# A change to a kernel

A Trainium2 kernel in Tile for eight cores. Each change is traced through the code before it is run; then its result is given, and at the end why.

## The inputs

From the reference program:

~~~python
D_MODEL = 1024
BATCH = 1
SEQ = 512
DEPTH = 2
GRID_W = 64
ROPE_THETA = 10000.0
EPS = 1e-6
Q_BLOCK = 128
MLA_HEADS = 8
MLA_Q_LORA = 256
MLA_KV_LORA = 128
MLA_NOPE = 64
MLA_ROPE = 32
MLA_V = 64
MLA_QK = MLA_NOPE + MLA_ROPE
GQA_HEADS = 8
GQA_KV_HEADS = 2
GQA_HEAD_DIM = 64
POOL_WINDOWS = (2, 4, 8, 16)
POOL_GROUPS = 4
POOL_GROUP = 128
POOL_WIDTH = POOL_GROUPS * POOL_GROUP
N_BRANCH = 3
MLA_OUT = MLA_HEADS * MLA_V
GQA_OUT = GQA_HEADS * GQA_HEAD_DIM
D_FF = 2816
CONV_W = 3
IN_SIZES = (MLA_Q_LORA, MLA_KV_LORA, MLA_ROPE,
            GQA_HEADS * GQA_HEAD_DIM, GQA_KV_HEADS * GQA_HEAD_DIM, GQA_KV_HEADS * GQA_HEAD_DIM,
            POOL_WIDTH, N_BRANCH * D_MODEL)
IN_WIDTH = (MLA_Q_LORA + MLA_KV_LORA + MLA_ROPE
            + (GQA_HEADS + 2 * GQA_KV_HEADS) * GQA_HEAD_DIM
            + POOL_WIDTH + N_BRANCH * D_MODEL)
kernel_name = 'hybrid_mla_gqa_pool_convffn_encoder'
~~~

The reference program's inputs, by name, type and shape, before any split over the cores:

~~~text
x: bfloat16 [1, 512, 1024]
attn_norm_g: bfloat16 [2, 1024]
w_in: bfloat16 [2, 1024, 4768]
mla_q_norm_g: bfloat16 [2, 256]
mla_w_uq: bfloat16 [2, 256, 768]
mla_kv_norm_g: bfloat16 [2, 128]
mla_w_ukv: bfloat16 [2, 128, 1024]
mla_q_head_g: bfloat16 [2, 96]
mla_k_head_g: bfloat16 [2, 96]
gqa_q_head_g: bfloat16 [2, 64]
gqa_k_head_g: bfloat16 [2, 64]
pool_w: bfloat16 [2, 4, 128, 128]
pool_scale: bfloat16 [2, 512]
w_branch_mla: bfloat16 [2, 512, 1024]
w_branch_gqa: bfloat16 [2, 512, 1024]
w_branch_pool: bfloat16 [2, 512, 1024]
w_out: bfloat16 [2, 1024, 1024]
ffn_norm_g: bfloat16 [2, 1024]
ffn_w_up: bfloat16 [2, 1024, 5632]
ffn_conv_w: bfloat16 [2, 3, 5632]
ffn_conv_b: bfloat16 [2, 5632]
ffn_w_down: bfloat16 [2, 2816, 1024]
~~~

## The kernel

This version passes the check below. Parts that the changes do not touch are left out, as marked.

~~~python
import numpy as np
import ml_dtypes
import concourse.bass as bass
from concourse import mybir
F32 = mybir.dt.float32
F32R = mybir.dt.float32r
F16 = mybir.dt.float16
BF = mybir.dt.bfloat16
AF = mybir.ActivationFunctionType
OP = mybir.AluOpType
EPS = 1e-6
ALL = [list(range(8))]
AXES = ("core_a", "core_b", "hbm")
S = 512
LNEXP = "natural_log_exp_and_others"
def input_shard_spec():
    return {
        "mla_w_uq": (None, None, AXES),
        "mla_w_ukv": (None, None, AXES),
        "pool_w": (None, ("core_a", "core_b"), None, "hbm"),
        "pool_scale": (None, AXES),
        "w_branch_mla": (None, None, AXES),
        "w_branch_gqa": (None, None, AXES),
        "w_branch_pool": (None, None, AXES),
        "w_out": (None, None, AXES),
        "ffn_w_down": (None, None, AXES),
    }
def _tables(rot):
    n_axis = rot // 4
    t = np.arange(S)
    inv = 10000.0 ** (-np.arange(n_axis, dtype=np.float64) / n_axis)
    ang = np.concatenate([(t // 64)[:, None] * inv, (t % 64)[:, None] * inv], axis=-1)
    return np.cos(ang).T.astype(np.float32), np.sin(ang).T.astype(np.float32)
def _swap(rot, base, n):
    m = np.zeros((n, n), np.float32)
    h = rot // 2
    for d in range(h):
        m[base + h + d, base + d] = -1.0
        m[base + d, base + h + d] = 1.0
    return m
def _mix():
    out = np.zeros((4, S, S), np.float32)
    for g, w in enumerate((2, 4, 8, 16)):
        for t in range(S):
            lo, hi = max(t - w // 2, 0), min(t + w - w // 2, S)
            out[g, lo:hi, t] = 1.0 / (hi - lo)
        out[g] -= np.eye(S, dtype=np.float32)
    return out.astype(np.float16)
NF, NH = 17, 13
MOVED = ({'addk': 'POOL', 'rowM3': 'DVE', 'rowM0': 'DVE', 'vM': 'ACT', 'rowG1': 'DVE', 'rowM2': 'DVE', 'rowM1': 'DVE', 'addq': 'POOL', 'zc': 'ACT', 'sqq1': 'DVE'}, {'vM': 'ACT', 'raw': 'DVE', 'zc': 'ACT', 'vG': 'ACT', 'rowM3': 'DVE', 'addq': 'POOL', 'addk': 'POOL', 'rowM2': 'DVE'})
ORDER = (
    "B0 rx B1 A0 lat gvt A1 vtr P0 raw vG sqg t1 rotg sqc kps t2 ssg ssc add ln_rsg P1 sqq1 sqq0 ln_rsc qps rsg pi "
    "g00 rsc kG g01 z qsq g02 kall g03 qraw ssq qG zc t1q ksq rotq t1k rotk ln_rsq SG2 t2q ssk SG1 rsq t2k y addq "
    "ln_rsk mxG2 rsk SG0 mxG1 g10 addk yT SG3 mxG0 g11 g20 g04 nmG2 nmG0 nmG1 g21 vt mrG1 mrG0 mrG2 g22 rowG0 rowG1 "
    "g12 kM rowG2 vtr2 TG1 vM qM TG0 xG1 TG2 g23 mxG3 xG0 SM3 SM0 xG2 nmG3 mxM3 SM2 pvG0 mrG3 mxM2 pvG1 rowG3 SM1 "
    "lnG0 mxM0 pvG2 rcG0 TG3 mxM1 g24 xG3 g05 g25 nmM2 nmM1 nmM0 g06 nmM3 oG0 mrM0 pvG3 rowM0 mrM1 mrM2 mrM3 lnG1 "
    "g26 rowM1 rowM2 TM0 rcG1 rowM3 TM1 xM0 TM2 oG1 TM3 xM1 g27 pvM0 xM2 gx2 g07 xM3 pvM1 gx0 pvM2 lnM0 g13 rcM0 "
    "pvM3 g14 oM0 lnM1 g15 rcM1 g16 g17 oM1 gx1 ",
    "B0 xh0 ssx A0 ln_rx rx P0 g10 g00 xh1 B1 A1 lat gvt P1 sqg raw ssg t1 rotg pi ln_rsg vtr g01 g11 t2 vG kps sqc "
    "g02 add g20 rsg g03 ssc g04 kG ln_rsc sqq0 qps qG g21 rsc z g22 qsq sqq1 g12 kall SG0 qraw SG1 vt g23 ksq rotk "
    "t1q t1k rotq zc g24 ssk t2k g25 ln_rsk g13 t2q ssq addk rsk mxG1 vtr2 SG3 ln_rsq mxG0 y addq vM kM rsq g14 "
    "nmG0 nmG1 yT SG2 mxG3 mrG0 mrG1 g15 rowG0 qM g26 rowG1 g16 TG0 nmG3 mxG2 SM0 xG0 SM1 mxM0 mrG3 SM2 rowG3 TG1 "
    "mxM2 SM3 xG1 TG3 nmM0 pvG0 nmM2 mxM1 xG3 mrM0 pvG1 g27 rowM0 nmG2 nmM1 mxM3 mrM2 lnG0 mrG2 mrM1 g17 rowG2 g05 "
    "rowM2 rcG0 TM0 nmM3 gx1 rowM1 TG2 xM0 mrM3 TM1 oG0 TM2 xG2 rowM3 pvM0 gx2 xM1 TM3 pvG2 xM2 g06 pvM1 xM3 pvG3 "
    "lnM0 g07 lnG1 pvM2 gx0 rcM0 pvM3 rcG1 oM0 lnM1 oG1 rcM1 oM1 ",
)
HS = (slice(0, 256), slice(256, 512))
NOSYNC = mybir.DependencyInfo(mybir.DependencyClass.NoSync, mybir.DependencyReason.DATA)
SYNC = mybir.DependencyInfo(mybir.DependencyClass.Sync, mybir.DependencyReason.DATA)
def kernel(tc, ins, outs):
    nc = tc.nc
    out = outs[0]
    V, A, PE, G, SP = nc.vector, nc.scalar, nc.tensor, nc.gpsimd, nc.sync
# ... lines 74 to 78 left out
    consts32 = {
# ... lines 80 to 83 left out
        "tg": np.stack([np.tile(cosg, (4, 1)), np.tile(sing, (4, 1))], axis=1),
# ... lines 85 to 96 left out
    ):
        class Pin:
            def __getattr__(self, f):
                return lambda *a, **k: tc.keep_in_program_order(getattr(G, f)(*a, **k))
        pin = Pin()
        def psum(dt=F32, shape=(128, 512)):
            return pp.tile(list(shape), dt, tag="mm", name="mm")
        def tmp(dt=F32, name="t", p=128):
            wide = dt in (F32, F32R)
            return tp.tile([p, 512], dt, tag="f" if wide else "h", bufs=NF if wide else NH, name=name)
        def act(o, i, f, **k):
            return A.activation(o, i, f, **k)
        idb = wp.tile([128, 128], BF, name="idb")
        A.dma_start(out=idb[:], in_=idb_d[:, :])
        xt = [ap_.tile([128, 2, 1024], BF, name=f"xt{h}", tag=f"eO{h}") for h in range(2)]
        for b in range(4):
            SP.dma_start(out=xt[b // 2][:, b % 2, :], in_=ins["x"][0, b * 128:(b + 1) * 128, :])
        ga = wp.tile([128, 8], BF, name="ga")
        A.dma_start(out=ga[:], in_=ins["attn_norm_g"][0].rearrange("(p j) -> p j", j=8))
        A.preload_act_table_set(LNEXP)
        W = [{}, {}]
        win = ins["w_in"]
        PIECES = (
# ... lines 120 to 124 left out
        def load_win(l, groups):
            src = win[l].rearrange("(p j) c -> p j c", j=8)
            ds = []
            for g in groups:
                precise = g < 2
                W[l]["in", g] = t = wp.tile([128, 8, 128], F32R if precise else BF, name=f"win{l}_{g}", tag=f"win{g}")
                for o, s, n in PIECES[g]:
                    ds.append((G if precise else SP).dma_start(out=t[:, :, o:o + n], in_=src[:, :, bass.ds(s, n)]))
            return ds
        load_win(0, (0, 1))
        def const(shape, dt, val, name):
            t = wp.tile(shape, dt, name=name)
            V.memset(t[:], val)
            return t
# ... lines 139 to 141 left out
        onesf = const([128, 128], F32, 1.0, "onesf")
        vG = const([128, 4, 128], F16, 1.0, "vG")
        vM = const([128, 4, 128], F16, 1.0, "vM")
        qG, kG, qM, kM, kall = (wp.tile([128, 512], F32R, name=n) for n in ("qG", "kG", "qM", "kM", "kall"))
        V.tensor_copy(kG[64:65], onesf[64:65, 0:1].to_broadcast([1, 512]))
        V.tensor_copy(kM[96:97], onesf[96:97, 0:1].to_broadcast([1, 512]))
        def rconst(shape, val, name):
            t = wp.tile(shape, F32R, name=name)
            V.tensor_scalar_mul(t[:], onesf[:shape[0], :shape[1]], val)
            return t
# ... lines 152 to 154 left out
        gaf = wp.tile([128, 8], F32, name="gaf")
        V.tensor_copy(gaf[:], ga[:])
        def gains(l):
            t = wp.tile([128, 9], BF, name=f"gains{l}")
            V.memset(t[:], 0.0)
            def col(c, a, n, p0=0):
                SP.dma_start(out=t[p0:p0 + n, c:c + 1], in_=a.rearrange("(p o) -> p o", o=1))
# ... lines 162 to 172 left out
        def load_up_proj(l):
            w = W[l]
            w["uqb"] = t = wp.tile([128, 2, 96], BF, name=f"uqb{l}")
            SP.dma_start(out=t[:], in_=ins["mla_w_uq"][l].rearrange("(p j) c -> p j c", j=2))
            w["ukvb"] = t = wp.tile([128, 128], BF, name=f"ukvb{l}")
            SP.dma_start(out=t[:], in_=ins["mla_w_ukv"][l])
            w["pw"] = t = wp.tile([128, 64], BF, name=f"pw{l}")
            SP.dma_start(out=t[:], in_=ins["pool_w"][l, 0])
        def prep(l):
            w = W[l]
            w["g"] = g = wp.tile([128, 9], F32, name=f"gainsf{l}")
            V.tensor_copy(g[:], w["gb"][:])
            w["uq"] = wp.tile([128, 2, 96], F32R, name=f"uq{l}")
            for j in range(2):
                V.tensor_scalar_mul(w["uq"][:, j, :], w["uqb"][:, j, :], g[:, 3 + j:4 + j])
            w["ukv"] = wp.tile([128, 128], F32R, name=f"ukv{l}")
            V.tensor_scalar_mul(w["ukv"][:], w["ukvb"][:], g[:, 5:6])
            w["Rk"] = wp.tile([96, 96], F32R, name=f"Rk{l}")
            V.tensor_scalar_mul(w["Rk"][:], Rm, g[:96, 2:3])
        def load_late(l, after=None):
            w = W[l]
            ds = []
            for k in ("pool", "gqa", "mla"):
                w[k] = t = wp.tile([128, 4, 128], BF, name=f"wb{k}{l}")
                ds.append(SP.dma_start(out=t[:], in_=ins[f"w_branch_{k}"][l].rearrange("(p j) c -> p j c", j=4)))
            w["out"] = t = wp.tile([128, 8, 128], BF, name=f"wo{l}")
            ds.append(SP.dma_start(out=t[:], in_=ins["w_out"][l].rearrange("(p j) c -> p j c", j=8)))
            w["cwb"] = cw = wp.tile([8, 352], BF, name=f"cw{l}")
            for h in range(2):
                ds.append(SP.dma_start(out=cw[4 * h:4 * h + 3, :], in_=ins["ffn_conv_w"][l, :, bass.ds(2816 * h + pid * 352, 352)]))
                ds.append(SP.dma_start(out=cw[4 * h + 3:4 * h + 4, :], in_=ins["ffn_conv_b"][l:l + 1, bass.ds(2816 * h + pid * 352, 352)]))
            return ds
        def prep_conv(l):
            w = W[l]
            w["cw"] = wp.tile([128, 3, 8], F32, name=f"cwt{l}")
            cps = psum(BF, (128, 3, 8))
            for i in range(3):
                n = 128 if i < 2 else 96
                PE.transpose(cps[:n, i, :], w["cwb"][:, 128 * i:128 * i + n], idb[:8, :8])
                V.tensor_copy(w["cw"][:n, i, :], cps[:n, i, :])
        def load_ffn(l):
            w = W[l]
            w["up"] = t = wp.tile([128, 8, 704], BF, name=f"up{l}", tag="up")
            usrc = ins["ffn_w_up"][l].rearrange("(p j) c -> p j c", j=8)
            ds = [SP.dma_start(out=t[:, :, 352 * h:352 * h + 352], in_=usrc[:, :, bass.ds(2816 * h + pid * 352, 352)]) for h in range(2)]
            w["down"] = t = wp.tile([128, 22, 128], BF, name=f"dn{l}", tag="dn")
            dsrc = ins["ffn_w_down"][l].rearrange("(r f) c -> r f c", f=352)
            for i in range(3):
                j = 8 if i < 2 else 6
                for r in range(8):
                    ds.append(SP.dma_start(out=t[16 * r:16 * r + 16, 8 * i:8 * i + j, :], in_=dsrc[r, 128 * i:128 * i + 16 * j, :].rearrange("(p j) c -> p j c", j=j)))
            return ds
        def behind(ds, i):
            for d in ds:
                tc.add_manual_dep(d.ins, i.ins.name, SYNC, reason="load after")
# ... lines 228 to 231 left out
        idh = wp.tile([128, 128], F16, name="idh")
        SP.dma_start(out=idh[:], in_=idh_d[:, :])
        tg = wp.tile([128, 2, 512], F32, name="tg")
        SP.dma_start(out=tg[:], in_=dram["tg"][:, :, :])
        load_win(0, (2,))
        tm = wp.tile([96, 2, 512], F32, name="tm")
        SP.dma_start(out=tm[:], in_=dram["tm"][:, :, :])
        mix = wp.tile([128, 4, 512], F16, name="mix")
        xo = ap_.tile([128, 4, 128], BF, name="xo")
        def load_first():
            return load_win(0, (3,)) + [
                SP.dma_start(out=mix[:], in_=mix_d[bass.ds(pid // 2, 1), :, :].rearrange("o (a p) t -> p (o a) t", p=128)),
            ] + load_win(0, (4, 5)) + [
                SP.dma_start(out=xo[:], in_=ins["x"][0, :, bass.ds(pid * 128, 128)].rearrange("(a p) c -> p a c", p=128)),
            ]
        def rstd(ssq, n, scale, bias, dt=F32, name="rs"):
            ln = tmp(name="ln")
            act(ln[:n], ssq, AF.Ln, scale=scale, bias=bias[:n, 0:1])
            r = tmp(dt, name)
            act(r[:n], ln[:n], AF.Exp, scale=-0.5)
            return r
        xa = [ap_.tile([128, 8, 256], F32R, name=f"xa{h}", tag=f"xa{h}") for h in range(2)]
        idr = wp.tile([128, 128], F32R, name="idr")
        V.tensor_copy(idr[:], idb[:])
        ssc = wp.tile([128, 4], F32, name="ssc")
        for b in range(4):
            junk = tp.tile([128, 1024], BF, tag="f", bufs=NF, name="junk")
            act(junk[:], xt[b // 2][:, b % 2, :], AF.Square, accum_out=ssc[:, b:b + 1])
        for j in range(8):
            tps = psum(BF)
            for b in range(4):
                PE.transpose(tps[:, 128 * b:128 * b + 128], xt[b // 2][:, b % 2, :].rearrange("t (p j) -> t j p", j=8)[:, j, :], idb[:])
            for h in range(2):
                if j < 5:
                    V.tensor_scalar_mul(xa[h][:, j, :], tps[:, HS[h]], gaf[:, j:j + 1])
                else:
                    act(xa[h][:, j, :], tps[:, HS[h]], AF.Identity, scale=gaf[:, j:j + 1])
        sscb = tmp(F32R, "sscb").rearrange("p (b c) -> p b c", b=4)
        sqs = psum()
        for b in range(4):
            V.tensor_scalar_mul(sscb[:, b, :], onesf[:], ssc[:, b:b + 1])
            PE.matmul(sqs[:, 128 * b:128 * b + 128], sscb[:, b, :], idr[:], start=True, stop=True, skip_group_check=True)
        srow = tmp(F32R, "srow", 1)
        V.tensor_copy(srow[:], sqs[0:1, :])
        rx = rstd(sqs[:], 128, 1.0 / 1024, eps1, name="rx")
        nrow = 1
        R_ = wp.tile([128, 352], F32R, name="swr")
        V.tensor_copy(R_[:], sw)
        Rg, Rm, blk = R_[:, 0:128], R_[:96, 128:224], R_[:, 224:352]
        x32 = None
        def own_slice():
            tps = psum(BF)
            for b in range(4):
                PE.transpose(tps[:, 128 * b:128 * b + 128], xo[:, b, :], idb[:])
            x = tp.tile([128, 512], F32, tag="x32", name="x32", bufs=2)
            V.tensor_copy(x[:], tps[:])
            return x
        def last_on_pool():
            return next(i for i in reversed(nc.cur_bb.bb.instructions) if i.engine == mybir.EngineType.Pool)
        def warm(n):
            p = psum()
            for _ in range(n):
                PE.matmul(p[:], ones_b[:], mix[:, 0, :], start=True, stop=True, skip_group_check=True)
        PAT = dict(repeat="R (p j) c -> S (R p) j c", sizes=dict(p=16))
        def gather(dsts_srcs):
            with tc.collective(replica_groups=ALL, shared_outs=[d for d, _, _ in dsts_srcs], sems=len(dsts_srcs)) as cc:
                ns = [cc.remote_dma_broadcast_einops(d, s, remote_sem=cc.sems[i], **p) for i, (d, s, p) in enumerate(dsts_srcs)]
                for i, (d, _, _) in enumerate(dsts_srcs):
                    cc.wait_inc(cc.sems[i], ns[i], acquire=[d])
        for l in range(2):
            w = W[l]
            D = {}
            E = {}
            moved = MOVED[l]
            def engine(name, usual):
                return {"POOL": pin, "DVE": V, "ACT": A}[moved.get(name, usual)]
            def copy(name, usual, o, i, scale=None):
                e = engine(name, usual)
                if e is A:
                    act(o, i, AF.Copy) if scale is None else act(o, i, AF.Identity, scale=scale)
                elif scale is None:
                    e.tensor_copy(o, i)
                else:
                    e.tensor_scalar_mul(o, i, scale)
            def op(name):
                def add(f):
                    E[name] = f
                    return f
                return add
            def at(name, f):
                E[name] = f
            def t(name, dt=F32, p=128):
                D[name] = r = tmp(dt, name, p)
                return r
            xh = [ap_.tile([128, 8, 256], F16, name=f"xh{h}", tag=f"xh{h}") for h in range(2)]
            oT = ap_.tile([128, 512], F16, name="oT")
            D["eP"], D["eG"] = (ap_.tile([128, 8, 512], F16, name=k, tag=f"eH{i}")[:, 0:4] for i, k in enumerate(("eP", "eG")))
            D["eM"] = ap_.tile([128, 6, 512], F16, name="eM", tag="eH2").rearrange("p j c -> p (j c)")[:, :2048].rearrange("p (h j c) -> p h j c", h=2, j=4)
            cq = ap_.tile([128, 2, 512], F32R, name="cq")
            def proj(key, g, h, js):
                src = xa if g < 2 else xh
                if key not in D:
                    D[key] = psum()
                for j in js:
                    PE.matmul(D[key][:, HS[h]], w["in", g][:, j, :], src[h][:, j, :], start=(j == 0), stop=(j == 7), skip_group_check=True)
            for h in range(2):
                at(f"B{h}", lambda h=h: proj("B", 0, h, range(8)))
                at(f"A{h}", lambda h=h: proj("A", 1, h, range(8)))
                at(f"P{h}", lambda h=h: proj("P", 2, h, range(8)))
                at(f"xh{h}", lambda h=h: pin.tensor_copy(xh[h][:], xa[h][:]))
            for b in range(3):
                for i in range(8):
                    at(f"g{b}{i}", lambda b=b, i=i: proj(f"g{b}", 3 + b, i // 4, range(2 * (i % 4), 2 * (i % 4) + 2)))
                @op(f"gx{b}")
                def _(b=b):
                    V.tensor_mul(t(f"gx{b}", F16)[:], D[f"g{b}"][:], D["rx"][:])
            def root(name, src, n, scale, bias):
                at("ln_" + name, lambda: act(t("ln_" + name)[:n], D[src][:n], AF.Ln, scale=scale, bias=bias[:n, 0:1]))
                at(name, lambda: act(t(name)[:n], D["ln_" + name][:n], AF.Exp, scale=-0.5))
            def mm(key, *pairs, n=128):
                def f():
                    D[key] = psum()
                    for i, (a, b) in enumerate(pairs):
                        a, b = (D[v][:] if isinstance(v, str) else v() if callable(v) else v for v in (a, b))
                        PE.matmul(D[key][:n], a, b, start=(i == 0), stop=(i == len(pairs) - 1))
                at(key, f)
            def add(name, a, b, n):
                at(name, lambda: engine(name, "DVE").tensor_add(D[a][:n], D[a][:n], D[b][:n]))
            if l == 1:
# ... lines 361 to 365 left out
            def _():
                V.tensor_mul(t("lat", F32R, 52)[:], D["B"][0:52], D["rx"][0:52])
                lat, ckv = D["lat"], t("ckv", F32R)
                with tc.collective(replica_groups=ALL, shared_outs=[cq[:], ckv[:], kall[64:96]], sems=3) as cc:
                    rows_ = dict(repeat="R p c -> S (R p) c")
                    n0 = cc.remote_dma_broadcast_einops(ckv[:], lat[32:48], remote_sem=cc.sems[0], **rows_)
                    n1 = cc.remote_dma_broadcast_einops(kall[64:96], lat[48:52], remote_sem=cc.sems[1], **rows_)
                    n2 = cc.remote_dma_broadcast_einops(cq[:], lat[0:32], remote_sem=cc.sems[2], **PAT)
                    cc.wait_inc(cc.sems[0], n0, acquire=[ckv[:]])
                    cc.wait_inc(cc.sems[1], n1, acquire=[kall[64:96]])
                    cc.wait_inc(cc.sems[2], n2, acquire=[cq[:]])
                if l == 0:
                    prep(0)
            at("gvt", lambda: V.tensor_mul(t("gvt", F16)[64:128], D["B"][64:128], D["rx"][64:128]))
            def vt(key, src):
                D[key] = psum(F16, (128, 4, 64))
                for b in range(4):
                    PE.transpose(D[key][:, b, :], D[src][64:128, 128 * b:128 * b + 128], idh[64:128, 64:128])
# ... lines 384 to 393 left out
            at("qG", lambda: V.tensor_mul(qG[0:64], D["t2"][0:64], D["rsg"][0:64]))
            at("kG", lambda: V.tensor_mul(kG[0:64], D["t2"][64:128], D["rsg"][64:128]))
            @op("sqc")
            def _():
                i = act(t("sqc", F32R)[:], D["ckv"][:], AF.Square)
                behind((load_first() if l == 0 else []) + load_late(l) + load_ffn(l), i)
                if l == 0:
                    gains(1)
                    load_up_proj(1)
# ... lines 403 to 412 left out
            root("rsk", "ssk", 96, 1.0 / 96, eps1)
            at("t1k", lambda: V.scalar_tensor_tensor(t("t1k")[:96], kall[:96], w["g"][:96, 2:3], tm[:, 0, :], op0=OP.mult, op1=OP.mult))
            at("t2k", lambda: V.tensor_mul(t("t2k")[:96], D["rotk"][:96], tm[:, 1, :]))
            add("addk", "t2k", "t1k", 96)
            at("kM", lambda: V.tensor_mul(kM[:96], D["t2k"][:96], D["rsk"][:96]))
            for j in range(2):
                at(f"sqq{j}", lambda j=j: engine(f"sqq{j}", "POOL").tensor_mul(t(f"sqq{j}", F32R)[:], cq[:, j, :], cq[:, j, :]))
            mm("qps", *((lambda j=j: w["uq"][:, j, :], cq[:, j, :]) for j in range(2)), n=96)
            at("qraw", lambda: copy("qraw", "ACT", t("qraw", F32R)[:96], D["qps"][:96], w["g"][:96, 1:2]))
            at("qsq", lambda: act(t("qsq", F32R)[:96], D["qps"][:96], AF.Square))
            at("t1q", lambda: engine("t1q", "POOL").tensor_mul(t("t1q")[:96], D["qraw"][:96], tm[:, 0, :]))
            mm("rotq", (Rm, lambda: D["qraw"][:96]), n=96)
            mm("ssq", (e_q[:], "sqq0"), (e_q[:], "sqq1"), (ones_r[:96, :96], lambda: D["qsq"][:96]), n=96)
            root("rsq", "ssq", 96, 1.0 / 96, eps2)
            at("t2q", lambda: V.tensor_mul(t("t2q")[:96], D["rotq"][:96], tm[:, 1, :]))
            add("addq", "t2q", "t1q", 96)
            at("qM", lambda: V.tensor_mul(qM[:96], D["t2q"][:96], D["rsq"][:96]))
            def head(H, q, k, d, v, o0, scale, dsts):
                QB = [slice(128 * b, 128 * b + 128) for b in range(4)]
                D["m" + H] = tp.tile([128, 4], F32, tag="m" + H, name="m")
                D["n" + H] = tp.tile([128, 4], BF, tag="nm" + H, name="nm")
                s0 = 64 - o0
                def scores(b):
                    s_ = D[f"S{H}{b}"] = psum()
                    PE.matmul(s_[:], q[0:d, QB[b]], k[0:d, :], start=True, stop=True)
                def back(b):
                    mr = D[f"mr{H}{b}"] = psum()
                    PE.matmul(mr[d:d + 1, 0:128], D["n" + H][:, b:b + 1], idb[:], start=True, stop=True)
                def turned(b):
                    s_ = D[f"T{H}{b}"] = psum()
                    for i in range(4):
                        PE.matmul(s_[:, QB[i]], k[0:d + 1, QB[i]], q[0:d + 1, QB[b]], start=True, stop=True, skip_group_check=True)
                def values(b):
                    if b % 2 == 0:
                        D[f"po{H}{b // 2}"] = psum()
                    p, x = D[f"po{H}{b // 2}"], D[f"x{H}{b}"]
                    for i in range(4):
                        PE.matmul(p[:, QB[b % 2]], v[:, i, :], x[:, QB[i]], start=(i == 0), stop=(i == 3), skip_group_check=True)
                for b in range(4):
                    at(f"S{H}{b}", lambda b=b: scores(b))
                    at(f"mx{H}{b}", lambda b=b: V.reduce_max(D["m" + H][:, b:b + 1], D[f"S{H}{b}"][:], axis=mybir.AxisListType.X))
                    at(f"nm{H}{b}", lambda b=b: V.tensor_scalar_mul(D["n" + H][:, b:b + 1], D["m" + H][:, b:b + 1], -1.0))
                    at(f"mr{H}{b}", lambda b=b: back(b))
                    at(f"row{H}{b}", lambda b=b: copy(f"row{H}{b}", "ACT", q[d:d + 1, QB[b]], D[f"mr{H}{b}"][d:d + 1, 0:128]))
                    at(f"T{H}{b}", lambda b=b: turned(b))
                    at(f"x{H}{b}", lambda b=b: act(t(f"x{H}{b}", F16)[:], D[f"T{H}{b}"][:], AF.Exp, scale=scale))
                    at(f"pv{H}{b}", lambda b=b: values(b))
                for h, hs in enumerate(HS):
                    r = f"rc{H}{h}"
                    po = f"po{H}{h}"
                    def lns(r=r, po=po):
                        D[r] = tp.tile([128, 256], F32, tag="rc", name="rc", bufs=3)
                        act(D[r][o0:o0 + 64], D[po][s0:s0 + 64, :256], AF.Ln)
                    at(f"ln{H}{h}", lns)
                    at(f"rc{H}{h}", lambda r=r: act(D[r][o0:o0 + 64], D[r][o0:o0 + 64], AF.Exp, scale=-1.0))
                    def norm(h=h, hs=hs, r=r, po=po):
                        V.tensor_mul(oT[o0:o0 + 64, hs], D[po][o0:o0 + 64, :256], D[r][o0:o0 + 64])
                        if h == 1:
                            gather(dsts)
                    at(f"o{H}{h}", norm)
            head("G", qG, kG, 64, vG, 64, 64 ** -0.5, [(D["eG"], oT[64:128], PAT)])
            head("M", qM, kM, 96, vM, 0, 96 ** -0.5, [(D["eM"][:, h], oT[0:64, HS[h]], PAT) for h in range(2)])
            at("pi", lambda: V.tensor_mul(t("pi", F16)[:], D["P"][:], D["rx"][:]))
            @op("z")
            def _():
                D["z"] = psum(F32, (128, 4, 64))
                for b in range(4):
                    PE.matmul(D["z"][:, b, :], D["pi"][:, 128 * b:128 * b + 128], w["pw"][:], start=True, stop=True, skip_group_check=True)
            @op("zc")
            def _():
                D["zc"] = tp.tile([128, 4, 64], F16, tag="z", name="z")
                copy("zc", "DVE", D["zc"][:], D["z"][:])
            mm("y", *((lambda b=b: D["zc"][:, b, :], mix[:, b, :]) for b in range(4)), n=64)
            @op("yT")
            def _():
                copy("yT", "ACT", t("yT", F16, 64)[:], D["y"][:64], w["g"][:64, 6:7])
                gather([(D["eP"], D["yT"][:], PAT)])
            order = ORDER[l].split()
            assert len(set(order)) == len(order) and set(order) <= set(E) | {"rx", "ln_rx", "ssx"}, set(order) - set(E)
            for name in (["xh0", "xh1"] if l == 0 else []) + order:
                if name in E:
                    E.pop(name)()
            assert not set(E) - {"rx"}, E
            rx = D["rx"]
            if l == 0:
                x32 = own_slice()
                load_win(1, (2, 3, 4, 5))
            pb = []
            for e, k in (("eP", "pool"), ("eG", "gqa")):
                p = psum()
                for j in range(4):
                    PE.matmul(p[:], w[k][:, j, :], D[e][:, j, :], start=(j == 0), stop=(j == 3))
                pb.append(p)
            prep_conv(l)
            warm(3)
            for b in (2, 1, 0):
                act(D[f"gx{b}"][:], D[f"gx{b}"][:], AF.Sigmoid)
            A.preload_act_table_set(LNEXP)
            xg = tmp(name="xg")
            act(xg[:], x32[:], AF.Identity, scale=w["g"][:, 7:8])
            mg, mt = tmp(F16, "mg"), tmp(F16, "mt")
            V.tensor_mul(mg[:], pb[0][:], D["gx2"][:])
            V.tensor_mul(mt[:], pb[1][:], D["gx1"][:])
            V.tensor_add(mg[:], mg[:], mt[:])
            eO = [ap_.tile([128, 8, 256], F16, name=f"eO{h}", tag=f"eO{h}") for h in range(2)]
            p = psum()
            mgs = []
            for h, hs in enumerate(HS):
                for j in range(4):
                    PE.matmul(p[:, hs], w["mla"][:, j, :], D["eM"][:, h, j, :], start=(j == 0), stop=(j == 3), skip_group_check=True)
                mt = tp.tile([128, 256], F16, tag="q", name="mt", bufs=4)
                V.tensor_mul(mt[:], p[:, hs], D["gx0"][:, hs])
                mh = tp.tile([128, 256], F16, tag="q", name="mh", bufs=4)
                V.tensor_add(mh[:], mg[:, hs], mt[:])
                mgs.append(mh)
            gather([(eO[h][:], mgs[h][:], PAT) for h in range(2)])
            warm(7)
            def update(p, mm, x32, xg, g, dst, dt, rows_at):
                xn = tp.tile([128, 512], F32, tag="x32", name="x32", bufs=2)
                sq = tmp(F32R, "sq")
                pays = []
                for h, hs in enumerate(HS):
                    mm(h)
                    pay = tp.tile([128, 256], dt, tag=f"pay{h}", name="pay")
                    V.scalar_tensor_tensor(pay[:], p[h][:, :256], g, xg[:, hs], op0=OP.mult, op1=OP.add)
                    pays.append(pay)
                    V.tensor_add(xn[:, hs], p[h][:, :256], x32[:, hs])
                    act(sq[:, hs], xn[:, hs], AF.Square)
                ps = psum()
                PE.matmul(ps[:], ones_r[:], sq[:], start=True, stop=True)
                sr = tmp(F32R, "srow", 1)
                act(sr[:], ps[0:1, :], AF.Copy)
                rows = tmp(F32R, "rows", 8)
                sends = [(dst[h][:], pays[h][:], PAT) for h in range(2)]
                sends.insert(rows_at, (rows[:], sr[:], dict(repeat="R p c -> S (R p) c")))
                gather(sends)
                return xn, rows
            p = [psum(), psum()]
            def mm_out(h):
                for j in range(8):
                    PE.matmul(p[h][:, :256], w["out"][:, j, :], eO[h][:, j, :], start=(j == 0), stop=(j == 7))
            xf = [ap_.tile([128, 8, 256], F16, name=f"xf{h}", tag=f"xa{h}") for h in range(2)]
            x32, rows = update(p, mm_out, x32, xg, w["g"][:, 7:8], xf, F16, 2)
            if l == 0:
                with tc.issue_after(last_on_pool()):
                    load_win(1, (0, 1))
                prep(1)
            eH = [ap_.tile([128, 8 if i < 2 else 6, 512], F16, name=f"eH{i}", tag=f"eH{i}") for i in range(3)]
            ps = {}
            def up(i, s, hs):
                n = 128 if i < 2 else 96
                c0 = 352 * s + 128 * i
                p = ps[i, s]
                for h in hs:
                    for j in range(8):
                        PE.matmul(p[:n, HS[h]], w["up"][:, j, c0:c0 + n], xf[h][:, j, :], start=(j == 0), stop=(j == 7), skip_group_check=True)
            cw = w["cw"]
            CH = [(i, s) for i in range(3) for s in range(2)]
            for s in range(2):
                ps[0, s] = psum()
            up(0, 0, (0,))
            up(0, 1, (0,))
            ssq = psum()
            PE.matmul(ssq[:], ones_r[:8, :], rows[:], start=True, stop=True)
            rf = rstd(ssq[:], 128, 1.0 / 1024, eps1, name="rf")
            A.preload_act_table_set("silu_and_others")
            up(0, 0, (1,))
            up(0, 1, (1,))
            Y, sgs = {}, {}
            for c in range(7):
                if c < 6:
                    i, s = CH[c]
                    n = 128 if i < 2 else 96
                    if c + 2 < 6:
                        ps[CH[c + 2]] = psum()
                    k = cw[:n, i, 4 * s:4 * s + 4]
                    u, a0, a2, y = (tmp(F16, nm) for nm in ("u", "a0", "a2", "y"))
                    V.tensor_mul(u[:n], ps[i, s][:n], rf[:n])
                    act(y[:n], u[:n], AF.Identity, scale=k[:, 1:2], bias=k[:, 3:4])
                    V.tensor_scalar_mul(a2[:n], u[:n], k[:, 2:3])
                    if c < 5:
                        act(a0[:n], u[:n], AF.Identity, scale=k[:, 0:1])
                    else:
                        V.tensor_scalar_mul(a0[:n], u[:n], k[:, 0:1])
                    Y[c] = (y, a0, a2, n)
                if c > 0:
                    i, s = CH[c - 1]
                    y, a0, a2, n = Y.pop(c - 1)
                    V.tensor_add(y[:n, :511], y[:n, :511], a2[:n, 1:])
                    V.tensor_add(y[:n, 1:], y[:n, 1:], a0[:n, :511])
                    if s == 0:
                        sg = sgs[i] = tmp(F16, "sg")
                        act(sg[:n], y[:n], AF.Silu)
                    else:
                        hd = tmp(F16, "hd")
                        V.tensor_mul(hd[:n], sgs[i][:n], y[:n])
                        gather([(eH[i][:], hd[:n], PAT)])
                if c < 4:
                    up(*CH[c + 2], (0, 1))
            A.preload_act_table_set(LNEXP)
            p = [psum(), psum()]
            def mm_down(h, parts=(2,)):
                for i in parts:
                    n = 8 if i < 2 else 6
                    for j in range(n):
                        PE.matmul(p[h][:, :256], w["down"][:, 8 * i + j, :], eH[i][:, j, HS[h]], start=(i + j == 0), stop=(i == 2 and j == n - 1))
            for i in range(2):
                for h in range(2):
                    mm_down(h, (i,))
                warm((3, 7)[i])
            if l == 0:
                xg = tmp(name="xg")
                act(xg[:], x32[:], AF.Identity, scale=w["g"][:, 8:9])
                xa = [ap_.tile([128, 8, 256], F32R, name=f"xa{h}", tag=f"xa{h}") for h in range(2)]
                x32, srow = update(p, mm_down, x32, xg, w["g"][:, 8:9], xa, F32R, 1)
                warm(12)
                nrow = 8
            else:
                of = []
                for h, hs in enumerate(HS):
                    mm_down(h)
                    xb = tp.tile([128, 256], BF, tag="q", name="xb", bufs=4)
                    V.tensor_add(xb[:], p[h][:, :256], x32[:, hs])
                    ofh = ap_.tile([128, 2, 1024], BF, name=f"of{h}", tag=f"eO{h}")
                    for b in range(2):
                        ops = psum(BF, (128, 128))
                        PE.transpose(ops[:], xb[:, 128 * b:128 * b + 128], idb[:])
                        os_ = tp.tile([128, 128], BF, tag="os", name="os", bufs=4)
                        V.tensor_copy(os_[:], ops[:])
                        of.append((ofh[:, b, :], os_[:], dict(repeat="R p c -> S p (R c)")))
                gather(of)
                for b in range(4):
                    SP.dma_start(out=out[0, 128 * b:128 * b + 128, :], in_=of[b][0])
~~~

## The check

Each version is built for the chip and then run in the instruction-level simulator with its race detector on. The run must end, and the outputs must be finite and agree with the reference within bounds. A version can fail by a data race, a semaphore race, a deadlock, NaN or inf, wrong values, a read of memory that it has not written, or a refusal by the build. The simulator fills memory that was never written with NaN and refuses most reads of bytes that still belong to an earlier tile. Tile gives a tile its slot at its first write; tiles of one tag take their slots in the order in which the code first writes them, while other ready work may be reordered; a deadlock over slots is found when the kernel is built. The race detector takes semaphore waits and drains, with what follows from them, as order. Queue order serves between TensorE's matmuls and transposes, except in the row-tile case below; on another engine it does not order a compute instruction's write after an earlier compute instruction's read, whatever the distance. It also counts as data races, when nothing orders them, two engines on one PSUM bank and 32-partition quadrant, reads included; two matmuls from different row tiles of one tiling mode into one bank and quadrant; and two Pool instructions in which different Q7 cores both read or both write the same 16 partitions, the cores being counted from each operand's start partition. A wait on an engine's compute instruction covers its earlier compute instructions. Most reads of SBUF or PSUM bytes last written under another tensor's name are refused, padding included.

## Change 1, to the kernel above

~~~diff
--- before.py
+++ after.py
@@ -47,6 +47,7 @@
         out[g] -= np.eye(S, dtype=np.float32)
     return out.astype(np.float16)
 NF, NH = 17, 13
+WARM = (3, 6, 3, 6, 6), (3, 6, 3, 6, 0)
 MOVED = ({'addk': 'POOL', 'rowM3': 'DVE', 'rowM0': 'DVE', 'vM': 'ACT', 'rowG1': 'DVE', 'rowM2': 'DVE', 'rowM1': 'DVE', 'addq': 'POOL', 'zc': 'ACT', 'sqq1': 'DVE'}, {'vM': 'ACT', 'raw': 'DVE', 'zc': 'ACT', 'vG': 'ACT', 'rowM3': 'DVE', 'addq': 'POOL', 'addk': 'POOL', 'rowM2': 'DVE'})
 ORDER = (
     "B0 rx B1 A0 lat gvt A1 vtr P0 raw vG sqg t1 rotg sqc kps t2 ssg ssc add ln_rsg P1 sqq1 sqq0 ln_rsc qps rsg pi "
@@ -210,6 +211,9 @@
                 n = 128 if i < 2 else 96
                 PE.transpose(cps[:n, i, :], w["cwb"][:, 128 * i:128 * i + n], idb[:8, :8])
                 V.tensor_copy(w["cw"][:n, i, :], cps[:n, i, :])
+            w["taps"] = t = wp.tile([96, 6, 96], F16, name=f"taps{l}")
+            for i in range(6):
+                V.tensor_scalar_mul(t[:, i, :], idh[:96, :96], w["cw"][:96, 2, i // 3 * 4 + i % 3:i // 3 * 4 + i % 3 + 1])
         def load_ffn(l):
             w = W[l]
             w["up"] = t = wp.tile([128, 8, 704], BF, name=f"up{l}", tag="up")
@@ -250,10 +254,11 @@
             r = tmp(dt, name)
             act(r[:n], ln[:n], AF.Exp, scale=-0.5)
             return r
-        xa = [ap_.tile([128, 8, 256], F32R, name=f"xa{h}", tag=f"xa{h}") for h in range(2)]
+        xab = ap_.tile([128, 2, 8, 256], F32R, name="xa", tag="xa")
+        xa = [xab[:, h] for h in range(2)]
         idr = wp.tile([128, 128], F32R, name="idr")
         V.tensor_copy(idr[:], idb[:])
-        ssc = wp.tile([128, 4], F32, name="ssc")
+        ssc = wp.tile([128, 4], F32R, name="ssc")
         for b in range(4):
             junk = tp.tile([128, 1024], BF, tag="f", bufs=NF, name="junk")
             act(junk[:], xt[b // 2][:, b % 2, :], AF.Square, accum_out=ssc[:, b:b + 1])
@@ -261,16 +266,14 @@
             tps = psum(BF)
             for b in range(4):
                 PE.transpose(tps[:, 128 * b:128 * b + 128], xt[b // 2][:, b % 2, :].rearrange("t (p j) -> t j p", j=8)[:, j, :], idb[:])
-            for h in range(2):
-                if j < 5:
-                    V.tensor_scalar_mul(xa[h][:, j, :], tps[:, HS[h]], gaf[:, j:j + 1])
-                else:
-                    act(xa[h][:, j, :], tps[:, HS[h]], AF.Identity, scale=gaf[:, j:j + 1])
-        sscb = tmp(F32R, "sscb").rearrange("p (b c) -> p b c", b=4)
+            tpv = tps.rearrange("p (h c) -> p h c", h=2)
+            if j < 5:
+                V.tensor_scalar_mul(xab[:, :, j, :], tpv, gaf[:, j:j + 1])
+            else:
+                act(xab[:, :, j, :], tpv, AF.Identity, scale=gaf[:, j:j + 1])
         sqs = psum()
         for b in range(4):
-            V.tensor_scalar_mul(sscb[:, b, :], onesf[:], ssc[:, b:b + 1])
-            PE.matmul(sqs[:, 128 * b:128 * b + 128], sscb[:, b, :], idr[:], start=True, stop=True, skip_group_check=True)
+            PE.matmul(sqs[:, 128 * b:128 * b + 128], ssc[:, b:b + 1].to_broadcast([128, 128]), idr[:], start=True, stop=True, skip_group_check=True)
         srow = tmp(F32R, "srow", 1)
         V.tensor_copy(srow[:], sqs[0:1, :])
         rx = rstd(sqs[:], 128, 1.0 / 1024, eps1, name="rx")
@@ -298,6 +301,18 @@
                 ns = [cc.remote_dma_broadcast_einops(d, s, remote_sem=cc.sems[i], **p) for i, (d, s, p) in enumerate(dsts_srcs)]
                 for i, (d, _, _) in enumerate(dsts_srcs):
                     cc.wait_inc(cc.sems[i], ns[i], acquire=[d])
+        class Sends:
+            def __init__(self, dsts, n):
+                self.block, self.n, self.sent = tc.collective(replica_groups=ALL, shared_outs=dsts, sems=n), n, []
+            def __call__(self, d, s, p):
+                if not self.sent:
+                    self.cc = self.block.__enter__()
+                sem = self.cc.sems[len(self.sent)]
+                self.sent.append((sem, self.cc.remote_dma_broadcast_einops(d, s, remote_sem=sem, **p), d))
+                if len(self.sent) == self.n:
+                    for sem, n, d in self.sent:
+                        self.cc.wait_inc(sem, n, acquire=[d])
+                    self.block.__exit__(None, None, None)
         for l in range(2):
             w = W[l]
             D = {}
@@ -325,8 +340,10 @@
                 return r
             xh = [ap_.tile([128, 8, 256], F16, name=f"xh{h}", tag=f"xh{h}") for h in range(2)]
             oT = ap_.tile([128, 512], F16, name="oT")
-            D["eP"], D["eG"] = (ap_.tile([128, 8, 512], F16, name=k, tag=f"eH{i}")[:, 0:4] for i, k in enumerate(("eP", "eG")))
-            D["eM"] = ap_.tile([128, 6, 512], F16, name="eM", tag="eH2").rearrange("p j c -> p (j c)")[:, :2048].rearrange("p (h j c) -> p h j c", h=2, j=4)
+            D["eP"] = ap_.tile([128, 8, 512], F16, name="eP", tag="eH0")[:, 0:4]
+            D["eG"], D["eM"] = (ap_.tile([128, n, 512], F16, name=k, tag=f"eH{i}").rearrange("p j c -> p (j c)")[:, :2048].rearrange("p (h j c) -> p h j c", h=2, j=4)
+                                for i, n, k in ((1, 8, "eG"), (2, 6, "eM")))
+            branch = Sends([D["eG"], D["eM"]], 4)
             cq = ap_.tile([128, 2, 512], F32R, name="cq")
             def proj(key, g, h, js):
                 src = xa if g < 2 else xh
@@ -338,7 +355,7 @@
                 at(f"B{h}", lambda h=h: proj("B", 0, h, range(8)))
                 at(f"A{h}", lambda h=h: proj("A", 1, h, range(8)))
                 at(f"P{h}", lambda h=h: proj("P", 2, h, range(8)))
-                at(f"xh{h}", lambda h=h: pin.tensor_copy(xh[h][:], xa[h][:]))
+                at(f"xh{h}", lambda h=h: pin.tensor_copy(xh[h][:], xa[h]))
             for b in range(3):
                 for i in range(8):
                     at(f"g{b}{i}", lambda b=b, i=i: proj(f"g{b}", 3 + b, i // 4, range(2 * (i % 4), 2 * (i % 4) + 2)))
@@ -427,7 +444,7 @@
             at("t2q", lambda: V.tensor_mul(t("t2q")[:96], D["rotq"][:96], tm[:, 1, :]))
             add("addq", "t2q", "t1q", 96)
             at("qM", lambda: V.tensor_mul(qM[:96], D["t2q"][:96], D["rsq"][:96]))
-            def head(H, q, k, d, v, o0, scale, dsts):
+            def head(H, q, k, d, v, o0, scale, dst):
                 QB = [slice(128 * b, 128 * b + 128) for b in range(4)]
                 D["m" + H] = tp.tile([128, 4], F32, tag="m" + H, name="m")
                 D["n" + H] = tp.tile([128, 4], BF, tag="nm" + H, name="nm")
@@ -467,11 +484,10 @@
                     at(f"rc{H}{h}", lambda r=r: act(D[r][o0:o0 + 64], D[r][o0:o0 + 64], AF.Exp, scale=-1.0))
                     def norm(h=h, hs=hs, r=r, po=po):
                         V.tensor_mul(oT[o0:o0 + 64, hs], D[po][o0:o0 + 64, :256], D[r][o0:o0 + 64])
-                        if h == 1:
-                            gather(dsts)
+                        branch(dst[:, h], oT[o0:o0 + 64, hs], PAT)
                     at(f"o{H}{h}", norm)
-            head("G", qG, kG, 64, vG, 64, 64 ** -0.5, [(D["eG"], oT[64:128], PAT)])
-            head("M", qM, kM, 96, vM, 0, 96 ** -0.5, [(D["eM"][:, h], oT[0:64, HS[h]], PAT) for h in range(2)])
+            head("G", qG, kG, 64, vG, 64, 64 ** -0.5, D["eG"])
+            head("M", qM, kM, 96, vM, 0, 96 ** -0.5, D["eM"])
             at("pi", lambda: V.tensor_mul(t("pi", F16)[:], D["P"][:], D["rx"][:]))
             @op("z")
             def _():
@@ -497,36 +513,34 @@
             if l == 0:
                 x32 = own_slice()
                 load_win(1, (2, 3, 4, 5))
-            pb = []
-            for e, k in (("eP", "pool"), ("eG", "gqa")):
-                p = psum()
-                for j in range(4):
-                    PE.matmul(p[:], w[k][:, j, :], D[e][:, j, :], start=(j == 0), stop=(j == 3))
-                pb.append(p)
+            p = psum()
+            for j in range(4):
+                PE.matmul(p[:], w["pool"][:, j, :], D["eP"][:, j, :], start=(j == 0), stop=(j == 3))
             prep_conv(l)
-            warm(3)
+            warm(WARM[l][0])
             for b in (2, 1, 0):
                 act(D[f"gx{b}"][:], D[f"gx{b}"][:], AF.Sigmoid)
             A.preload_act_table_set(LNEXP)
             xg = tmp(name="xg")
             act(xg[:], x32[:], AF.Identity, scale=w["g"][:, 7:8])
-            mg, mt = tmp(F16, "mg"), tmp(F16, "mt")
-            V.tensor_mul(mg[:], pb[0][:], D["gx2"][:])
-            V.tensor_mul(mt[:], pb[1][:], D["gx1"][:])
-            V.tensor_add(mg[:], mg[:], mt[:])
+            mg = tmp(F16, "mg")
+            V.tensor_mul(mg[:], p[:], D["gx2"][:])
             eO = [ap_.tile([128, 8, 256], F16, name=f"eO{h}", tag=f"eO{h}") for h in range(2)]
-            p = psum()
             mgs = []
             for h, hs in enumerate(HS):
-                for j in range(4):
-                    PE.matmul(p[:, hs], w["mla"][:, j, :], D["eM"][:, h, j, :], start=(j == 0), stop=(j == 3), skip_group_check=True)
-                mt = tp.tile([128, 256], F16, tag="q", name="mt", bufs=4)
-                V.tensor_mul(mt[:], p[:, hs], D["gx0"][:, hs])
-                mh = tp.tile([128, 256], F16, tag="q", name="mh", bufs=4)
-                V.tensor_add(mh[:], mg[:, hs], mt[:])
+                m = mg[:, hs]
+                for e, k, b in (("eG", "gqa", 1), ("eM", "mla", 0)):
+                    p = psum()
+                    for j in range(4):
+                        PE.matmul(p[:, :256], w[k][:, j, :], D[e][:, h, j, :], start=(j == 0), stop=(j == 3))
+                    mt = tp.tile([128, 256], F16, tag="q", name="mt", bufs=6)
+                    V.tensor_mul(mt[:], p[:, :256], D[f"gx{b}"][:, hs])
+                    mh = tp.tile([128, 256], F16, tag="q", name="mh", bufs=6)
+                    V.tensor_add(mh[:], m, mt[:])
+                    m = mh[:]
                 mgs.append(mh)
             gather([(eO[h][:], mgs[h][:], PAT) for h in range(2)])
-            warm(7)
+            warm(WARM[l][1])
             def update(p, mm, x32, xg, g, dst, dt, rows_at):
                 xn = tp.tile([128, 512], F32, tag="x32", name="x32", bufs=2)
                 sq = tmp(F32R, "sq")
@@ -543,7 +557,7 @@
                 sr = tmp(F32R, "srow", 1)
                 act(sr[:], ps[0:1, :], AF.Copy)
                 rows = tmp(F32R, "rows", 8)
-                sends = [(dst[h][:], pays[h][:], PAT) for h in range(2)]
+                sends = [(dst[h], pays[h][:], PAT) for h in range(2)]
                 sends.insert(rows_at, (rows[:], sr[:], dict(repeat="R p c -> S (R p) c")))
                 gather(sends)
                 return xn, rows
@@ -551,7 +565,8 @@
             def mm_out(h):
                 for j in range(8):
                     PE.matmul(p[h][:, :256], w["out"][:, j, :], eO[h][:, j, :], start=(j == 0), stop=(j == 7))
-            xf = [ap_.tile([128, 8, 256], F16, name=f"xf{h}", tag=f"xa{h}") for h in range(2)]
+            xfb = ap_.tile([128, 2, 8, 256], F16, name="xf", tag="xa")
+            xf = [xfb[:, h] for h in range(2)]
             x32, rows = update(p, mm_out, x32, xg, w["g"][:, 7:8], xf, F16, 2)
             if l == 0:
                 with tc.issue_after(last_on_pool()):
@@ -579,23 +594,35 @@
             up(0, 0, (1,))
             up(0, 1, (1,))
             Y, sgs = {}, {}
-            for c in range(7):
-                if c < 6:
-                    i, s = CH[c]
-                    n = 128 if i < 2 else 96
-                    if c + 2 < 6:
-                        ps[CH[c + 2]] = psum()
-                    k = cw[:n, i, 4 * s:4 * s + 4]
-                    u, a0, a2, y = (tmp(F16, nm) for nm in ("u", "a0", "a2", "y"))
+            eH2 = eH[2].rearrange("p j c -> p (j c)").rearrange("p (h j c) -> p h j c", h=2, j=6)
+            hidden = Sends([eH[0][:], eH[1][:], eH2], 4)
+            T = {}
+            def taps(c, u, hs):
+                if c not in T:
+                    T[c] = psum()
+                a, b = hs.start, hs.stop
+                for k in (1, 0, 2):
+                    lo, hi = max(a, 1 - k), min(b, 513 - k)
+                    PE.matmul(T[c][:96, lo:hi], w["taps"][:, 3 * (c - 4) + k, :], u[:96, lo + k - 1:hi + k - 1], start=(k == 1), stop=(k == 2), skip_group_check=True)
+            for c in range(6):
+                i, s = CH[c]
+                n = 128 if i < 2 else 96
+                if c + 2 < 6:
+                    ps[CH[c + 2]] = psum()
+                k = cw[:n, i, 4 * s:4 * s + 4]
+                u = tmp(F16, "u")
+                if c < 4:
+                    a0, a2, y = (tmp(F16, nm) for nm in ("a0", "a2", "y"))
                     V.tensor_mul(u[:n], ps[i, s][:n], rf[:n])
                     act(y[:n], u[:n], AF.Identity, scale=k[:, 1:2], bias=k[:, 3:4])
                     V.tensor_scalar_mul(a2[:n], u[:n], k[:, 2:3])
-                    if c < 5:
-                        act(a0[:n], u[:n], AF.Identity, scale=k[:, 0:1])
-                    else:
-                        V.tensor_scalar_mul(a0[:n], u[:n], k[:, 0:1])
+                    act(a0[:n], u[:n], AF.Identity, scale=k[:, 0:1])
                     Y[c] = (y, a0, a2, n)
-                if c > 0:
+                else:
+                    for hs in HS:
+                        V.tensor_mul(u[:n, hs], ps[i, s][:n, hs], rf[:n, hs])
+                    Y[c] = u
+                if 0 < c < 5:
                     i, s = CH[c - 1]
                     y, a0, a2, n = Y.pop(c - 1)
                     V.tensor_add(y[:n, :511], y[:n, :511], a2[:n, 1:])
@@ -606,32 +633,41 @@
                     else:
                         hd = tmp(F16, "hd")
                         V.tensor_mul(hd[:n], sgs[i][:n], y[:n])
-                        gather([(eH[i][:], hd[:n], PAT)])
+                        hidden(eH[i][:], hd[:n], PAT)
                 if c < 4:
                     up(*CH[c + 2], (0, 1))
+            taps(4, Y[4], slice(0, 512))
+            sg = tmp(F16, "sg")
+            act(sg[:96], T[4][:96], AF.Silu, bias=cw[:96, 2, 3:4])
+            hd = tmp(F16, "hd")
+            for h, hs in enumerate(HS):
+                taps(5, Y[5], hs)
+                V.scalar_tensor_tensor(hd[:96, hs], T[5][:96, hs], cw[:96, 2, 7:8], sg[:96, hs], op0=OP.add, op1=OP.mult)
+                hidden(eH2[:, h], hd[:96, hs], PAT)
             A.preload_act_table_set(LNEXP)
             p = [psum(), psum()]
             def mm_down(h, parts=(2,)):
                 for i in parts:
                     n = 8 if i < 2 else 6
                     for j in range(n):
-                        PE.matmul(p[h][:, :256], w["down"][:, 8 * i + j, :], eH[i][:, j, HS[h]], start=(i + j == 0), stop=(i == 2 and j == n - 1))
+                        PE.matmul(p[h][:, :256], w["down"][:, 8 * i + j, :], eH[i][:, j, HS[h]] if i < 2 else eH2[:, h, j, :], start=(i + j == 0), stop=(i == 2 and j == n - 1))
             for i in range(2):
                 for h in range(2):
                     mm_down(h, (i,))
-                warm((3, 7)[i])
+                warm(WARM[l][2 + i])
             if l == 0:
                 xg = tmp(name="xg")
                 act(xg[:], x32[:], AF.Identity, scale=w["g"][:, 8:9])
-                xa = [ap_.tile([128, 8, 256], F32R, name=f"xa{h}", tag=f"xa{h}") for h in range(2)]
+                xab = ap_.tile([128, 2, 8, 256], F32R, name="xa", tag="xa")
+                xa = [xab[:, h] for h in range(2)]
                 x32, srow = update(p, mm_down, x32, xg, w["g"][:, 8:9], xa, F32R, 1)
-                warm(12)
+                warm(WARM[l][4])
                 nrow = 8
             else:
                 of = []
                 for h, hs in enumerate(HS):
                     mm_down(h)
-                    xb = tp.tile([128, 256], BF, tag="q", name="xb", bufs=4)
+                    xb = tp.tile([128, 256], BF, tag="q", name="xb", bufs=6)
                     V.tensor_add(xb[:], p[h][:, :256], x32[:, hs])
                     ofh = ap_.tile([128, 2, 1024], BF, name=f"of{h}", tag=f"eO{h}")
                     for b in range(2):
~~~

### Trace

**1. Hunks in order.**
- `WARM`: a table of counts for `warm`.
- `prep_conv`: new `taps{l}`, [96, 6, 96] F16, 1152 B per partition.
- `xab`: one [128, 2, 8, 256] F32R tile under tag `xa`, replacing `xa0` and `xa1`. `ssc` becomes F32R, and `sscb` goes.
- `Sends`: a collective opened at its first send and closed at its last.
- `eG` becomes a [128, 2, 4, 256] view in slot `eH1`, as `eM` already was in `eH2`. `branch` takes 4 sends.
- `norm`: one send per half of each head.
- Merge: gqa and mla by halves, with tag `q` at 6 slots.
- `xfb`: one tile under tag `xa`.
- Conv: chunks 4 and 5 go through PE in `T[4]` and `T[5]`. `hidden` takes 4 sends. `eH2` is a view by halves.
- `mm_down` indexes `eH2`. The second `xab` and the `xb` slots follow.

**2. Taps weights.** `w["cw"][:96, 2, i // 3 * 4 + i % 3 ...]` gives columns 0, 1, 2 for i = 0..2 and 4, 5, 6 for i = 3..5. The loop above writes `w["cw"][:n, 2, :]` with n = 96, so all 96 rows and 8 columns exist. `idh` is loaded by SP before the layer loop. Each slice is a 96 x 96 diagonal of one tap. The local `t` hides nothing needed in that function.

**3. Row sums.** The stationary operand is `ssc[:, b:b + 1].to_broadcast([128, 128])`. Does it give the old result? out[m, n] = sum over k of ssc[k, b] * idr[k, n] = ssc[n, b] for each m, as ones times `ssc` did. The column step is 0. The Trainium skill's TensorE page puts fast weight load's column step between -1023 and 1024, which contains 0. Four single matmuls write disjoint 128-column spans, so clearing the bank's bits loses no sum.

Is an F32R `accum_out` legal? It is a 4-byte SBUF write, and ScalarE computes in fp32. Every value passed through F32R before in `sscb`, so precision is not newly lost. Whether the builder counts F32R as low precision for an accumulator is not shown by the lines; this remains a residual doubt.

**4. The xa tile.** `tpv` is [128, 2, 256], and `xab[:, :, j, :]` has the same shape with a step of 2048 elements between halves. Dim 0 alone carries the partitions. j = 0..4 go through VectorE and 5..7 through ScalarE, so every byte is written. Each instruction has one PSUM input.

The slot is 2*8*256*4 = 16384 B, the sum of the old two. `xf` waits for all readers of `xa`: the `A`, `B` and `xh` ops, all earlier in code. The later `xab` waits for the `up` reads, also earlier. No reader of an old tile follows a first write of the new one. `dst[h]` is now a view, and `gather` passes it on as it did `D["eM"][:, h]`.

**5. Branch sends.** `branch(dst[:, h], oT[o0:o0 + 64, hs], PAT)`: the source is 64 x 256 per core, p = 16 and j = 4, so the destination is [128, 4, 256], which matches `dst[:, h]`. In layer 0's ORDER the sends stand as oG0, oG1, oM0, oM1, and in layer 1's the same: four sends, so `len(self.sent) == self.n` holds at oM1.

Does another collective open inside? `lat` and `yT` both stand before oG0 in both orders, so none is nested. Pool's pinned names (`xh`, `addk`, `addq`, `t1q`, `sqq0`, and in layer 1 `sqq1`) also all precede oG0, so none queues behind one of these sends. The four semaphores differ, one per send, which answers the DMA page's warning about two transfers sharing a count.

Is a half overwritten while its send reads? oG1 writes columns 256:512 while the first send reads 0:256. The M head uses partitions 0:64. These are disjoint.

Are the slots free at oG0? In layer 1, `eH1` and `eH2` were last read by layer 0's `mm_down`, which comes earlier in code and waits on nothing here. The reads of `eG` and `eM` come after `wait_inc(..., acquire=[d])` at oM1.

**6. Merge.** Per half, `p` is [128, 256] in a fresh bank, and the four j steps read `D[e][:, h, j, :]`. The sum is mg + gqa * gx1 + mla * gx0, as before. Tag `q` sees mt, mh, mt, mh for each half: 8 tiles over 6 slots. The seventh and eighth need slots of half 0's first `mt` and first `mh`, both dead once half 0's final add has run. Only half 0's last `mh` is held for the gather. No cycle.

**7. Conv loop by hand.**
- c = 0: chunk (0,0) is computed, and `up` runs chunk 2.
- c = 2: chunk 1 finishes, and send 0 goes to `eH[0]`.
- c = 4: `u` is made in two halves, `Y.pop(3)` finishes (1,1), and send 1 goes to `eH[1]`.
- c = 5: only `u` is made, since `0 < c < 5` is false.

`Y[4]` and `Y[5]` therefore hold whole tiles of 96 written rows.

**8. Taps ranges.** For `slice(0, 512)`:
- k = 1: 0:512 from u 0:512.
- k = 0: 1:512 from u 0:511.
- k = 2: 0:511 from u 1:512.

For 0:256, k = 2 reads u 1:257; both halves of `u` were written in the loop, so column 256 exists. For 256:512, k = 0 reads 255:511 and k = 2 covers 256:511 from 257:512. k = 0 weights t - 1 and k = 2 weights t + 1, as the `a0` and `a2` adds did. `start` falls on k = 1, which covers the whole range, so later taps add.

**9. Shared bank T[5].** Half 1's `start` clears bits of the whole bank. Half 0 is then complete, and the PSUM page says only bits are cleared, not data. Does PE write half 1 while VectorE reads half 0? That would be a collision. The read precedes `taps(5, Y[5], hs)` of the second trip in code, and Tile serializes two engines on one bank within a tensor. It closes as order, not race.

`V.scalar_tensor_tensor` takes one PSUM tensor, `sg` from SBUF and an F32 [96, 1] scalar at partition 0; (T + bias) * silu(gate) equals the former product. Silu takes `cw[:96, 2, 3:4]` as bias while its table is still loaded.

**10. Hidden sends.** Rows 96 give j = 6: `eH2[:, h]` is [128, 6, 256], and `mm_down` reads `eH2[:, h, j, :]` for j < 6. Sends are eH0, eH1 and two halves: four, so the block closes. No other gather stands between. hd's second half is written in columns apart from those being sent. After the first `hd`, 10 more F16 tiles are allocated before the close, over 13 slots whose former users are dead, so no slot hangs on the close. The `eP`, `eG` and `eM` readers all precede `mgs`, so the slots free up.

**11. Remaining.** `warm` only writes scratch banks; `WARM[1][4]` is never used. SBUF grows by 2304 + 1024 B; the total cannot be formed from the printed lines. `gains` is partly left out, but its columns are untouched.

**12. Weighing.** Shapes, counts and tap ranges agree. The riskiest new access is PE's second write into `T[5]` beside VectorE's read, closed by Tile's bank-level dependency and the code order of `taps(5, Y[5], hs)`. The doubts left are the F32R accumulator at build and a collective held open across other work. The forecast is a pass.

Verdict before the run: it passes the check (chance of passing: 75 in 100).

### Result

The version was refused by the build.

~~~text
ValueError: Not accumulating in float32! This might be a precision bug. Fix or silence `with nc.allow_low_precision(reason=...):`
~~~

## Trying a fix

Step 3 left this as its residual doubt: `ssc`, now F32R, receives `accum_out=ssc[:, b:b + 1]`, and the message's "Not accumulating in float32!" refuses that accumulator. The repair can accumulate in an F32 `ssc` and round once into an F32R tile, which the broadcast stationary operand reads; `sscb` stays gone.

~~~diff
--- before.py
+++ after.py
@@ -259,5 +259,6 @@
         idr = wp.tile([128, 128], F32R, name="idr")
         V.tensor_copy(idr[:], idb[:])
-        ssc = wp.tile([128, 4], F32R, name="ssc")
+        ssc = wp.tile([128, 4], F32, name="ssc")
+        sscr = wp.tile([128, 4], F32R, name="sscr")
         for b in range(4):
             junk = tp.tile([128, 1024], BF, tag="f", bufs=NF, name="junk")
@@ -272,7 +273,8 @@
             else:
                 act(xab[:, :, j, :], tpv, AF.Identity, scale=gaf[:, j:j + 1])
+        V.tensor_copy(sscr[:], ssc[:])
         sqs = psum()
         for b in range(4):
-            PE.matmul(sqs[:, 128 * b:128 * b + 128], ssc[:, b:b + 1].to_broadcast([128, 128]), idr[:], start=True, stop=True, skip_group_check=True)
+            PE.matmul(sqs[:, 128 * b:128 * b + 128], sscr[:, b:b + 1].to_broadcast([128, 128]), idr[:], start=True, stop=True, skip_group_check=True)
         srow = tmp(F32R, "srow", 1)
         V.tensor_copy(srow[:], sqs[0:1, :])
~~~

The four `accum_out` columns are F32 again, as in the version that passed, and `V.tensor_copy` rounds all of them to F32R before the matmuls read them. The new tile holds 16 bytes per partition before padding. The early refusal may have hidden a second fault: the zero-step F32R stationary operand, the collectives held open over other work, or the SBUF total. The traced shapes and counts agree, so a pass is more likely than not. Chance of passing: 77 in 100.

The patched version passed the check.

The run confirms that an F32 accumulator clears the refusal and that no second fault stood behind it for the check; the patched version was not run on a chip. The patch cures the fault for the check. It gives up only the direct use of `ssc` as matmul operand, at the price of one VectorE copy. The pass covers the sends and taps only together, so no hunk is proven alone.

## Why change 1 failed

The rule, which the message supplies for this `act`, is that its accumulator output must be plain float32 unless the code silences the test with `nc.allow_low_precision(reason=...)`. The printed lines around this `act` open no such block. In the passing kernel the same `act` line was protected by `ssc` being F32. F32R entered only afterwards, through `V.tensor_scalar_mul(sscb[:, b, :], onesf[:], ssc[:, b:b + 1])`, which is no accumulation.

On a chip. The build refuses this version, so no program exists and nothing reaches a chip.

The trace in hindsight. Step 3 reached the right line and asked the right question, "Is an F32R `accum_out` legal?". It then argued from 4-byte size, from ScalarE's fp32 arithmetic and from the values having passed through F32R in `sscb` before. None of these bears on the builder's test of the accumulator's type. It left the matter as "a residual doubt", and step 12 still forecast a pass. The statement of the check lists a refusal by the build, and the printed code showed the pattern: the old `ssc` was F32, with a separate F32R copy made for the matmul. Dropping that copy by retyping the accumulator was the thing to distrust.

Step 5 says that layer 1's ORDER has the same sequence of sends as layer 0's. It does not: layer 1 names oG0, oM0, oG1, oM1. There are still four sends, oM1 is still the last, and the sources and destinations stay disjoint, so its conclusion does not hang on that. The patched version keeps those lines and passes.

To carry over. When a change retypes a tile that a ScalarE `activation` writes through `accum_out`, check that it is still plain float32, or that the instruction stands under `nc.allow_low_precision(reason=...)`: without that, F32R is refused as low-precision accumulation even though it has four bytes. A matmul that needs F32R can take a separate copy.
